# A change to a kernel

A Trainium2 kernel in raw Bass. Each change is traced through the code before it is run; then its result is given, and at the end why.

## The inputs

From the reference program:

~~~python
D_MODEL = 1024
BATCH = 1
SEQ = 1024
DEPTH = 2
POOL_WINDOWS = (2, 4, 8, 16)
N_POOL_GROUPS = 4
POOL_GROUP = D_MODEL // N_POOL_GROUPS
HEAD_DIM = 64
N_HEADS = D_MODEL // HEAD_DIM
N_KV_HEADS = 4
GROUP_SIZE = N_HEADS // N_KV_HEADS
N_BRANCH = 3
CMP_LEN = 32
CMP_STRIDE = 16
CMP_HIDDEN = 4 * HEAD_DIM
SLC_LEN = 64
N_SEL = 4
WINDOW = 256
Q_BLOCK = 128
FORCED_SCORE = 1.0e4
N_BUCKETS = 32
MAX_DISTANCE = 128
D_FF = (7 * D_MODEL) // 2
N_EXPERTS = 8
TOP_K = 2
EPS = 1e-6
NEG = -1e30
TINY = 1e-30
kernel_name = "yoco_pool_nsa_moe_hybrid"
_drawn_inputs = setup_inputs
def setup_inputs(seed: int = 0) -> dict:
    key = jax.random.key(seed)
    ks = iter(jax.random.split(key, 32))
    f32 = jnp.float32
    def nrm(shape, fan_in):
        return jax.random.normal(next(ks), shape, f32) * (fan_in ** -0.5)
    def gain(shape):
        return 1.0 + 0.05 * jax.random.normal(next(ks), shape, f32)
    n_a = DEPTH // 2
    n_b = DEPTH - n_a
    n_dense = (DEPTH + 1) // 2
    n_moe = DEPTH // 2
    HD = N_HEADS * HEAD_DIM
    return {
        "x": jax.random.normal(next(ks), (BATCH, SEQ, D_MODEL), f32),
        "rel_bias": 0.5 * jax.random.normal(next(ks), (N_BUCKETS, N_HEADS), f32),
        "norm_mix": gain((DEPTH, D_MODEL)),
        "norm_ffn": gain((DEPTH, D_MODEL)),
        "pool_w": nrm((n_a, N_POOL_GROUPS, POOL_GROUP, POOL_GROUP), POOL_GROUP),
        "pool_scale": gain((n_a, D_MODEL)),
        "norm_kv": gain((D_MODEL,)),
        "w_kv": nrm((D_MODEL, 2 * N_BRANCH * N_KV_HEADS * HEAD_DIM), D_MODEL),
        "g_k": gain((N_BRANCH, HEAD_DIM)),
        "cmp_pos": 0.1 * jax.random.normal(next(ks), (2, CMP_LEN, HEAD_DIM), f32),
        "cmp_w1": nrm((2, CMP_LEN * HEAD_DIM, CMP_HIDDEN), CMP_LEN * HEAD_DIM),
        "cmp_w2": nrm((2, CMP_HIDDEN, HEAD_DIM), CMP_HIDDEN),
        "w_qg": nrm((n_b, D_MODEL, HD + N_BRANCH * N_HEADS), D_MODEL),
        "g_q": gain((n_b, HEAD_DIM)),
        "w_o": nrm((n_b, HD, D_MODEL), HD),
        "ffn_wg": nrm((n_dense, D_MODEL, D_FF), D_MODEL),
        "ffn_wu": nrm((n_dense, D_MODEL, D_FF), D_MODEL),
        "ffn_wd": nrm((n_dense, D_FF, D_MODEL), D_FF),
        "router": nrm((n_moe, D_MODEL, N_EXPERTS), D_MODEL),
        "moe_wg": nrm((n_moe, N_EXPERTS, D_MODEL, D_FF), D_MODEL),
        "moe_wu": nrm((n_moe, N_EXPERTS, D_MODEL, D_FF), D_MODEL),
        "moe_wd": nrm((n_moe, N_EXPERTS, D_FF, D_MODEL), D_FF),
    }
def setup_inputs(seed=0):
    import zlib
    import numpy as np
    out = dict(_drawn_inputs(seed))
    spreads = {}
    factors = {'norm_kv': 2.702, 'g_k': 4.384, 'g_q': 4.023}
    for name, (base, spread) in spreads.items():
        noise = np.random.default_rng([zlib.crc32(name.encode()), seed]).standard_normal(out[name].shape)
        drawn = base * np.exp(spread * noise) if base else spread * noise
        out[name] = __import__('jax').numpy.asarray(drawn.astype(out[name].dtype))
    for name, factor in factors.items():
        out[name] = (out[name] * factor).astype(out[name].dtype)
    return out
~~~

## The kernel

This version passes the check below. Parts that the changes do not touch are left out, as marked.

~~~python
import concourse.bass as bass
from concourse import mybir
from contextlib import ExitStack, contextmanager
F32, F32R, I32, U32 = mybir.dt.float32, mybir.dt.float32r, mybir.dt.int32, mybir.dt.uint32
ALU, ACT, AX = mybir.AluOpType, mybir.ActivationFunctionType, mybir.AxisListType
SEQ, TILES, EPS = 1024, 8, 1e-6
N_GRP, GRP = 4, 256
N_EXP = 8
N_HEADS, N_KV, DH = 16, 4, 64
N_BUCKETS = 32
NEG, LOWEST = -1e30, -3.0e38
NEAR, CB = 384, 120
VEC = NEAR + 16 * 128
# ... lines 14 to 28 left out
P = 128
# ... lines 30 to 38 left out
def swiglu_jobs(nc, name, wgu, wd, jobs, n_jobs, gather, y_rows, ident, widths):
    with ExitStack() as ctx:
        new_semaphore = ctx.enter_context(phase_semaphores(nc))
        def sb(n, shape, dt=F32):
            return ctx.enter_context(nc.sbuf_tensor(f"{name}_{n}", shape, dt))
        def sem(n):
            return new_semaphore(f"{name}_{n}")
# ... lines 46 to 71 left out
        s_tr, s_tr_hi, s_tr_lo = sem("tr_done"), sem("tr_hi_done"), sem("tr_lo_done")
# ... lines 73 to 108 left out
        def _(pool):
# ... lines 110 to 114 left out
            with pool.Fori(0, job_count(pool)) as j:
# ... lines 116 to 119 left out
                def store(tiles):
                    pool.dma_start(y_rows[:, bass.ds(base, tiles), :], yacc[:, 0:tiles, :]).then_inc(s_stored, 16)
# ... lines 122 to 242 left out
        def _(pe):
# ... lines 244 to 254 left out
            with pe.Fori(0, job_count(pe)) as j:
                def job(tiles):
# ... lines 257 to 269 left out
                    def down(q, b):
# ... lines 271 to 273 left out
                        for u in range(2 * tiles):
# ... lines 275 to 277 left out
                            for a in range(GROUP):
                                rows = slice(t * P, (t + 1) * P)
# ... lines 280 to 303 left out
        self.eng, self.sem, self.base, self.n = eng, sem, base, 0
    def step(self, instruction):
        self.n += 1
        instruction.then_inc(self.sem, 1)
        self.eng.wait_ge(self.sem, self.base + self.n)
# ... lines 309 to 319 left out
def begun(i, n):
    return not isinstance(i, int) or i >= n
def broadcast_rows(vector, n):
    return vector.to_broadcast([P, n])
def pool_mixer(nc, x, gain_mix, gain_ffn, pool_scale, pool_w, bands, x_mid, h_ffn):
    with ExitStack() as ctx:
        new_semaphore = ctx.enter_context(phase_semaphores(nc))
        def sb(n, shape, dt=F32):
            return ctx.enter_context(nc.sbuf_tensor(f"pool_{n}", shape, dt))
        def sem(n):
            return new_semaphore(f"pool_{n}")
# ... lines 331 to 344 left out
        s_const, s_mid_out, s_hf_out = sem("const"), [sem(f"mid_out{s}") for s in range(2)], [sem(f"hf_out{s}") for s in range(2)]
# ... lines 346 to 348 left out
        s_half, s_seen = sem("half"), sem("seen")
# ... lines 350 to 360 left out
            def tile(i, s):
                sp.wait_ge(s_mid, i + 1)
                sp.dma_start(mid_t[bass.ds(i, 1), :, :].rearrange("a p d -> p (a d)"), mid[s][:, :]).then_inc(s_mid_out[s], 16)
                sp.wait_ge(s_hf, i + 1)
                sp.dma_start(h_t[bass.ds(i, 1), :, :].rearrange("a p d -> p (a d)"), hf[s][:, :]).then_inc(s_hf_out[s], 16)
# ... lines 366 to 373 left out
            def tile(i, s):
                chain = Chain(pool, s_pool, i * 2)
                for half in range(2):
                    col = slice(2 * half + s, 2 * half + s + 1)
                    pool.wait_ge(s_sq, i * 2 + half + 1)
                    pool.sem_inc(s_seen, 1)
                    row_rstd(pool, chain, rs[:, col], ss[:, col], D, minus_half[:, :]).then_inc(s_rs, 1)
# ... lines 381 to 387 left out
            def tile(i, s):
                act.wait_ge(s_x[s], (i - s) * 8 + 16)
                if begun(i, 1):
                    act.wait_ge(s_sq, i * 2)
                    act.wait_ge(s_rs, i * 2)
                act.activation(squares[:, :], xt[s][:, :], ACT.Square, accum_out=ss[:, s:s + 1]).then_inc(s_sq, 1)
                act.wait_ge(s_d, i + 1)
                if begun(i, 2):
                    act.wait_ge(s_y, i - 1)
                act.copy(diff[s][:, :, :], d_ps[s][:, :, :]).then_inc(s_diff, 1)
                act.wait_ge(s_mid, i + 1)
                if not isinstance(i, int) or i + 2 < TILES:
                    load(i + 2, s)
                act.wait_ge(s_sq, i * 2 + 1)
                act.activation(squares[:, :], mid[s][:, :], ACT.Square, accum_out=ss[:, 2 + s:3 + s]).then_inc(s_sq, 1)
# ... lines 403 to 406 left out
            def tile(i, s):
                chain = Chain(dve, s_dve, i)
                dve.wait_ge(s_rs, i * 2 + 1)
                if begun(i, 2):
                    dve.wait_ge(s_d, i)
                dve.scalar_tensor_tensor(out=xh[s][:, :], in0=xt[s][:, :], scalar=rs[:, s:s + 1], in1=g_mix[:, :],
                                         op0=ALU.mult, op1=ALU.mult).then_inc(s_xh, 1)
                dve.wait_ge(s_y, i + 1)
                if begun(i, 2):
                    dve.wait_ge(s_mid_out[s], (i - s) * 8)
                    dve.wait_ge(s_hf_out[s], (i - s) * 8)
                chain.step(dve.tensor_tensor(mid[s][:, :], y_ps[s][:, :], g_scale[:, :], ALU.mult))
                dve.tensor_tensor(mid[s][:, :], mid[s][:, :], xt[s][:, :], ALU.add).then_inc(s_mid, 1)
                dve.wait_ge(s_rs, i * 2 + 2)
                dve.wait_ge(s_mid, i + 1)
                dve.scalar_tensor_tensor(out=hf[s][:, :], in0=mid[s][:, :], scalar=rs[:, 2 + s:3 + s], in1=g_ffn[:, :],
                                         op0=ALU.mult, op1=ALU.mult).then_inc(s_hf, 1)
# ... lines 424 to 427 left out
            def tile(i, s):
                pe.wait_ge(s_xh, i + 1)
                if begun(i, 2):
                    pe.wait_ge(s_diff, i - 1)
                for c in range(KT):
                    g = c // 2
                    last = pe.matmul(d_ps[s][:, c, :], xh[s][:, c * P:(c + 1) * P], band[:, 1 if begun(i, 1) else 0, g, :],
                                     start=True, stop=not begun(i, 1))
                    if begun(i, 1):
                        last = pe.matmul(d_ps[s][:, c, :], xh[1 - s][:, c * P:(c + 1) * P], band[:, 2, g, :],
                                         start=False, stop=True)
                last.then_inc(s_d, 1)
                pe.wait_ge(s_diff, i + 1)
                if begun(i, 2):
                    pe.wait_ge(s_mid, i - 1)
                for g in range(N_GRP):
                    for k in range(2):
                        last = pe.matmul(y_ps[s][:, g * GRP:(g + 1) * GRP], diff[s][:, 2 * g + k, :], w[:, g, k, :],
                                         start=(k == 0), stop=(k == 1))
                last.then_inc(s_y, 1)
            pairs(pe, tile)
def add_norm(nc, name, a, b, gain, x_out, h_out, ident, xt_hi=None, xt_lo=None, router=None, logits=None):
    with ExitStack() as ctx:
        new_semaphore = ctx.enter_context(phase_semaphores(nc))
        def sb(n, shape, dt=F32):
            return ctx.enter_context(nc.sbuf_tensor(f"{name}_{n}", shape, dt))
        def sem(n):
            return new_semaphore(f"{name}_{n}")
# ... lines 456 to 469 left out
        s_const, s_half, s_seen = sem("const"), sem("half"), sem("seen")
        s_in = [sem(f"in{s}") for s in range(2)]
        s_out = [sem(f"out{s}") for s in range(2)]
        s_x, s_sq, s_rs, s_pool, s_h, s_t, s_hi, s_lo, s_l = (
# ... lines 474 to 476 left out
        def rows(dram, i):
# ... lines 478 to 484 left out
            def tile(i, s):
                sp.wait_ge(s_x, i + 1)
                sp.dma_start(rows(x_out, i), xt[s][:, :]).then_inc(s_out[s], 16)
                if h_out is not None:
                    sp.wait_ge(s_h, i + 1)
                    sp.dma_start(rows(h_out, i), ht[s][:, :]).then_inc(s_out[s], 16)
# ... lines 491 to 497 left out
            def tile(i, s):
                pool.wait_ge(s_sq, i + 1)
                pool.sem_inc(s_seen, 1)
                chain = Chain(pool, s_pool, i)
                row_rstd(pool, chain, rs[:, s:s + 1], ss[:, s:s + 1], D, minus_half[:, :]).then_inc(s_rs, 1)
            pairs(pool, tile)
        @block.scalar
        def _(act):
# ... lines 506 to 510 left out
            def tile(i, s):
                act.wait_ge(s_x, i + 1)
                if not isinstance(i, int) or i + 2 < TILES:
                    load(i + 2, s)
                if begun(i, 1):
                    act.wait_ge(s_sq, i)
                    act.wait_ge(s_rs, i)
                act.activation(squares[:, :], xt[s][:, :], ACT.Square, accum_out=ss[:, s:s + 1]).then_inc(s_sq, 1)
                act.wait_ge(s_t, i + 1)
                if router is None:
                    act.copy(xt_hi[:, :, bass.ds(i * P, P)], t_ps[s][:, :, :]).then_inc(s_hi, 1)
                else:
                    if begun(i, 2):
                        act.wait_ge(s_l, i - 1)
                    act.copy(hT[s][:, :, :], t_ps[s][:, :, :]).then_inc(s_hi, 1)
            pairs(act, tile)
        @block.vector
        def _(dve):
            if n_const:
                dve.wait_ge(s_const, 16 * n_const)
            def tile(i, s):
                dve.wait_ge(s_in[s], (i - s) * 16 + 32)
                if begun(i, 2):
                    dve.wait_ge(s_out[s], (i - s) * (16 if h_out is not None else 8))
                dve.tensor_tensor(xt[s][:, :], at[s][:, :], bt[s][:, :], ALU.add).then_inc(s_x, 1)
                dve.wait_ge(s_x, i + 1)
                dve.wait_ge(s_rs, i + 1)
                if begun(i, 2):
                    dve.wait_ge(s_t, i - 1)
                if gain is None:
                    dve.tensor_scalar(ht[s][:, :], xt[s][:, :], rs[:, s:s + 1], None, ALU.mult).then_inc(s_h, 1)
                else:
                    dve.scalar_tensor_tensor(out=ht[s][:, :], in0=xt[s][:, :], scalar=rs[:, s:s + 1], in1=g[:, :],
                                             op0=ALU.mult, op1=ALU.mult).then_inc(s_h, 1)
                if router is None:
                    dve.wait_ge(s_hi, i + 1)
                    dve.tensor_tensor(xt_lo[:, :, bass.ds(i * P, P)], t_ps[s][:, :, :], xt_hi[:, :, bass.ds(i * P, P)],
                                      ALU.subtract).then_inc(s_lo, 1)
                else:
                    dve.wait_ge(s_l, i + 1)
                    dve.tensor_copy(logits[:, bass.ds(i, 1), :], l_ps[s][:, :].rearrange("p (a e) -> p a e", a=1)).then_inc(s_lo, 1)
            pairs(dve, tile)
        @block.tensor
        def _(pe):
            if n_const:
                pe.wait_ge(s_const, 16 * n_const)
            def tile(i, s):
                pe.wait_ge(s_h, i + 1)
                if begun(i, 2):
                    pe.wait_ge(s_lo, i - 1)
                for k in range(KT):
                    last = pe.transpose(t_ps[s][:, k, :], ht[s][:, k * P:(k + 1) * P], ident)
                last.then_inc(s_t, 1)
                if router is not None:
                    pe.wait_ge(s_hi, i + 1)
                    for k in range(KT):
                        last = pe.matmul(l_ps[s][:, :], hT[s][:, k, :], r[:, k, :], start=(k == 0), stop=(k == KT - 1))
                    last.then_inc(s_l, 1)
            pairs(pe, tile)
def project(nc, name, xt_hi, xt_lo, w, w_gain, n_chunks, out):
    C = 512
    with ExitStack() as ctx:
        new_semaphore = ctx.enter_context(phase_semaphores(nc))
        def sb(n, shape, dt=F32):
            return ctx.enter_context(nc.sbuf_tensor(f"{name}_{n}", shape, dt))
        def sem(n):
            return new_semaphore(f"{name}_{n}")
        HK = KT // 2
        raw = [sb(f"raw{s}", [P, HK, C]) for s in range(2)]
# ... lines 580 to 584 left out
        s_raw = [sem(f"raw{s}") for s in range(2)]
        s_out = [sem(f"out{s}") for s in range(4)]
        s_gain, s_scaled, s_hi, s_lo, s_first_half, s_ready, s_copied = (
# ... lines 588 to 599 left out
        def _(pool):
            with pool.Fori(0, n_chunks) as c:
                for i in range(TILES):
                    pool.wait_ge(s_copied, c * TILES + (i + 1 + TILES))
                    pool.dma_start(out[i * P:(i + 1) * P, bass.ds(c * C, C)], ot[i % 4][:, :]).then_inc(s_out[i % 4], 16)
            for s in range(4):
                pool.wait_ge(s_out[s], 16 * 2 * n_chunks)
        @block.scalar
        def _(act):
            if w_gain is not None:
                act.wait_ge(s_gain, 16)
            with act.Fori(0, n_chunks) as c:
                for half in range(2):
# ... lines 613 to 624 left out
                    act.copy(w_hi[half][:, :, :], raw[half][:, :, :]).then_inc(s_hi, 1)
        @block.vector
        def _(dve):
            dve.sem_inc(s_lo, 2)
            dve.sem_inc(s_copied, TILES)
            def copy_out(c, i):
                dve.wait_ge(s_ready, c * TILES + (i + 2))
                if begun(c, 1) or i >= 4:
                    dve.wait_ge(s_out[i % 4], c * 32 + 16 * (i // 4))
                dve.tensor_copy(ot[i % 4][:, :], ps[i][:, :]).then_inc(s_copied, 1)
            def split(c, half):
                dve.wait_ge(s_hi, c * 2 + half + 1)
                dve.tensor_tensor(w_lo[half][:, :, :], raw[half][:, :, :], w_hi[half][:, :, :], ALU.subtract).then_inc(s_lo, 1)
# ... lines 638 to 652 left out
        def _(pe):
            pe.sem_inc(s_first_half, 1)
            pe.sem_inc(s_ready, 1)
            with pe.Fori(0, n_chunks) as c:
                for half in range(2):
                    pe.wait_ge(s_lo, c * 2 + half + 3)
                    for i in range(TILES):
                        if half == 0:
                            pe.wait_ge(s_copied, c * TILES + (i + 1))
                        for k in range(HK):
                            kk = half * HK + k
                            rows = slice(i * P, (i + 1) * P)
                            pe.matmul(ps[i][:, :], xt_hi[:, kk, rows], w_hi[half][:, k, :], start=(kk == 0), stop=False)
                            pe.matmul(ps[i][:, :], xt_hi[:, kk, rows], w_lo[half][:, k, :], start=False, stop=False)
                            last = pe.matmul(ps[i][:, :], xt_lo[:, kk, rows], w_hi[half][:, k, :],
                                             start=False, stop=(kk == KT - 1))
                        if half == 1:
# ... lines 670 to 676 stand in the diff
        def sb(n, shape, dt=F32):
            return ctx.enter_context(nc.sbuf_tensor(f"heads_{n}", shape, dt))
        def sem(n):
            return new_semaphore(f"heads_{n}")
        raw = [sb(f"raw{s}", [P, NH, DH]) for s in range(2)]
        squares = sb("squares", [P, NH, DH])
        ss = [sb(f"ss{s}", [P, NH]) for s in range(2)]
# ... lines 684 to 695 stand in the diff
        s_sq, s_ss, s_rs, s_norm, s_hi, s_lo, s_tr, s_out = (
            sem(n) for n in ("sq", "ss", "rs", "norm", "hi", "lo", "tr", "out"))
        block = ctx.enter_context(nc.Block())
        chunks = ((0, 3 * 512, N_HEADS), (N_HEADS, 512, N_KV), (N_HEADS + N_KV, 1024, N_KV))
        @block.sync
        def _(sp):
            sp.dma_start(kg[:, :, :], k_gain.to_broadcast([P, 2 * N_KV * DH]).rearrange("p (h d) -> p h d", d=DH)).then_inc(s_const, 16)
            sp.dma_start(gate_raw[:, :, :], qkv[:, 5 * 512:5 * 512 + 3 * N_HEADS].rearrange("(i p) n -> p i n", p=P)).then_inc(s_gate, 16)
            def tile(i, s):
                if begun(i, 2):
                    sp.wait_ge(s_lo, i - 1)
                for h0, col, n in chunks:
                    sp.dma_start(raw[s][:, h0:h0 + n, :], qkv[bass.ds(i * P, P), col:col + n * DH]
                                 .rearrange("p (h d) -> p h d", d=DH)).then_inc(s_raw[s], 16)
            pairs(sp, tile)
        @block.gpsimd
        def _(pool):
            pool.memset(minus_half[:, :], -0.5).then_inc(s_half, 1)
            pool.wait_ge(s_half, 1)
            def tile(i, s):
                pool.wait_ge(s_ss, i + 1)
                pool.sem_inc(s_seen, 1)
                row_rstd(pool, Chain(pool, s_pool, i), ss[s][:, :], ss[s][:, :], DH, minus_half[:, :]).then_inc(s_rs, 1)
                for half in range(2):
                    pool.wait_ge(s_out, i * 3 + half + 1)
                    pool.dma_start(qt_dram[bass.ds(i * P, P), half * 8 * P:(half + 1) * 8 * P], qt[half][:, :, :].bitcast(F32)
                                   ).then_inc(s_qt_out[half], 16)
            pairs(pool, tile)
            for s in range(2):
                pool.wait_ge(s_qt_out[s], 16 * TILES)
        @block.scalar
# ... lines 727 to 743 stand in the diff
                        act.wait_ge(s_qt_out[half], i * 16)
                    act.copy(qt[half][:, :, :], q_ps[half][:, :, :]).then_inc(s_out, 1)
                act.wait_ge(s_tr, i * 3 + 3)
                for half in range(2):
# ... lines 748 to 754 stand in the diff
            chain = Chain(dve, s_chain, 0)
# ... lines 756 to 773 stand in the diff
        def _(pe):
            def tile(i, s):
                pe.wait_ge(s_lo, i + 1)
                if begun(i, 1):
# ... lines 778 to 793 stand in the diff
        def sb(n, shape, dt=F32):
            return ctx.enter_context(nc.sbuf_tensor(f"cmp_{n}", shape, dt))
        def sem(n):
            return new_semaphore(f"cmp_{n}")
        MP = SEQ // 2
        zrow = [sb(f"zrow{s}", [P, MP // P, N_KV, 2, DH]) for s in range(2)]
        zt = [sb(f"zt{s}", [P, N_KV, MP + 8]) for s in range(2)]
        posT = sb("posT", [P, 2, 16])
        w1s = [sb(f"w1s{s}", [P, 16, 2 * P]) for s in range(2)]
        w2s = sb("w2s", [P, 2, 2, DH])
        blk = [sb(f"blk{s}", [P, N_KV, NBL]) for s in range(2)]
        hidT = [sb(f"hidT{s}", [P, 2, N_KV, NBL]) for s in range(2)]
        kc = sb("kc", [NBL, N_KV, DH])
        sq = sb("sq", [NBL, N_KV, DH])
        ss = sb("ss", [NBL, N_KV])
        minus_half = sb("minus_half", [NBL, N_KV])
        kg = sb("kg", [NBL, DH])
        kst = sb("kst", [NBL, N_KV, 2, DH])
        t_ps = [ctx.enter_context(nc.psum_tensor(f"cmp_t{s}", [P, MP], F32)) for s in range(4)]
        h_ps = [ctx.enter_context(nc.psum_tensor(f"cmp_h{s}", [P, N_KV, NBL], F32)) for s in range(2)]
        o_ps = [ctx.enter_context(nc.psum_tensor(f"cmp_o{s}", [NBL, N_KV, DH], F32)) for s in range(2)]
        s_const, s_z, s_half, s_zero = sem("const"), sem("z"), sem("half"), sem("zero")
# ... lines 816 to 822 stand in the diff
            for z in range(2):
                src = qkv[:, z * 256:(z + 1) * 256].rearrange("(m p l) (g d) -> p m g l d", p=P, l=2, d=DH)
                for m in range(MP // P):
                    for g in range(N_KV):
                        sp.dma_start(zrow[z][:, m, g, :, :], src[:, m, g, :, :]).then_inc(s_z, 16)
            sp.dma_start(posT[:, :, :], pos).then_inc(s_const, 16)
            for z in range(2):
# ... lines 830 to 835 stand in the diff
                pool.memset(zt[z][:, :, MP:MP + 8], 0.0).then_inc(s_zero, 1)
            pool.memset(minus_half[:, :], -0.5).then_inc(s_half, 1)
            pool.wait_ge(s_half, 1)
            pool.wait_ge(s_ss, 1)
            row_rstd(pool, Chain(pool, s_pool, 0), ss[:, :], ss[:, :], DH, minus_half[:, :]).then_inc(s_rs, 1)
        @block.scalar
        def _(act):
            for z in range(2):
                for g in range(N_KV):
                    act.wait_ge(s_tr, z * N_KV + g + 1)
                    act.copy(zt[z][:, g, 0:MP], t_ps[g][:, :]).then_inc(s_zt, 1)
# ... lines 847 to 850 left out
            act.wait_ge(s_norm, 1)
            for a in range(2):
                act.copy(kst[:, :, a, :], kc[:, :, :]).then_inc(s_st, 1)
            act.wait_ge(s_ktr, 1)
            for g in range(N_KV):
                for copy in range(2):
                    act.copy(kct[:, g, copy * NBL:(copy + 1) * NBL], t_ps[g][:, 0:NBL]).then_inc(s_fin, 1)
            act.wait_ge(s_fin, 2 * N_KV)
        @block.vector
        def _(dve):
            dve.wait_ge(s_const, 16 * 6)
            dve.wait_ge(s_zero, 2)
            dve.wait_ge(s_zt, 2 * N_KV)
            for z in range(2):
                for l in range(16):
                    n = z * 16 + l
                    if n >= 2:
                        dve.wait_ge(s_h_step, n - 1)
# ... lines 869 to 878 left out
            chain.step(dve.tensor_tensor(kc[:, :, :], kc[:, :, :],
                                         ss[:, :].rearrange("p (h a) -> p h a", a=1).to_broadcast([NBL, N_KV, DH]), ALU.mult))
            dve.tensor_tensor(kc[:, :, :], kc[:, :, :],
                              kg[:, :].rearrange("p (a d) -> p a d", a=1).to_broadcast([NBL, N_KV, DH]), ALU.mult).then_inc(s_norm, 1)
        @block.tensor
        def _(pe):
            pe.wait_ge(s_z, 16 * 2 * (MP // P) * N_KV)
            for z in range(2):
                for g in range(N_KV):
                    if z == 1:
                        pe.wait_ge(s_zt, g + 1)
                    for m in range(MP // P):
                        last = pe.transpose(t_ps[g][:, m * P:(m + 1) * P], zrow[z][:, m, g, :, :].rearrange("p l d -> p (l d)"), ident)
                    last.then_inc(s_tr, 1)
            for z in range(2):
                for l in range(16):
# ... lines 895 to 902 left out
                    if l < 15:
                        last.then_inc(s_h_step, 1)
                    else:
                        pe.wait_ge(s_h, z * 2 + 2)
                        pe.sem_inc(s_h_step, 1)
            for z in range(2):
                pe.wait_ge(s_hid, z * 2 + 2)
                for g in range(N_KV):
                    for n in range(2):
                        last = pe.matmul(o_ps[z][:, g, :], hidT[z][:, n, g, :], w2s[:, z, n, :], start=(n == 0), stop=(n == 1))
                last.then_inc(s_o, 1)
            pe.wait_ge(s_st, 2)
# ... lines 915 to 921 stand in the diff
        tab = ctx.enter_context(nc.sbuf_tensor("bias_tab", [NB1, N_HEADS], F32))
# ... lines 923 to 947 stand in the diff
            for n, (a, b) in enumerate(spans):
                dve.wait_ge(s_mm, n + 1)
                dve.tensor_copy(vec[:, a:b], ps[n][:, 0:b - a]).then_inc(s_copy, 1)
        @block.tensor
        def _(pe):
            pe.wait_ge(s_in, 32)
            pe.wait_ge(s_neg, 1)
            for n, (a, b) in enumerate(spans):
                pe.matmul(ps[n][:, 0:b - a], tab[:, :], hot[:, a:b], start=True, stop=True).then_inc(s_mm, 1)
def attend(nc, qkv, qt_dram, kt, kct, vc, gates, win, cmpb, sel_const, row_valid, ident, ot_dram):
    with ExitStack() as ctx:
        new_semaphore = ctx.enter_context(phase_semaphores(nc))
        def sb(n, shape, dt=F32):
            return ctx.enter_context(nc.sbuf_tensor(f"att_{n}", shape, dt))
        def sem(n):
            return new_semaphore(f"att_{n}")
        R = N_HEADS // N_KV
        NBL, NSB = 64, 16
        vs, vw = sb("vs", [P, TILES, N_KV * DH]), sb("vw", [P, TILES, N_KV * DH])
        qt = [sb(f"qt{s}", [P, N_HEADS, P], F32R) for s in range(2)]
        p_slc = [sb(f"p_slc{s}", [P, R, SEQ]) for s in range(2)]
        p_win = [sb(f"p_win{s}", [P, R, 3 * P]) for s in range(2)]
        p_cmp = [sb(f"p_cmp{s}", [P, N_HEADS, NBL]) for s in range(2)]
        shares = sb("shares", [P, N_HEADS, NBL])
# ... lines 972 to 974 left out
        mx, neg_max, sums, scale = sb("mx", [P, 8, 2]), sb("neg_max", [P, 8]), sb("sums", [P, 8]), sb("scale", [P, 8])
        c_mx, c_rs = sb("c_mx", [P, N_HEADS]), sb("c_rs", [P, N_HEADS])
        c_scale = [sb(f"c_scale{s}", [P, N_HEADS]) for s in range(2)]
# ... lines 978 to 985 left out
        s_const, s_qt = sem("const"), [sem(f"qt{s}") for s in range(2)]
# ... lines 987 to 990 left out
        s_tr, s_pt_act, s_pt_dve, s_pv, s_oevac = (sem(n) for n in ("tr", "pt_act", "pt_dve", "pv", "oevac"))
        s_chain, s_ot_out = sem("chain"), [sem(f"ot_out{s}") for s in range(2)]
# ... lines 993 to 1016 left out
        def _(sp):
            sp.dma_start(vs[:, :, :], qkv[:, 768:1024].rearrange("(i p) n -> p i n", p=P)).then_inc(s_const, 16)
            sp.dma_start(vw[:, :, :], qkv[:, 1280:1536].rearrange("(i p) n -> p i n", p=P)).then_inc(s_const, 16)
            sp.dma_start(consts[:, :, :], sel_const).then_inc(s_const, 16)
            sp.dma_start(valid[:, :], row_valid).then_inc(s_const, 16)
# ... lines 1022 to 1071 left out
        def _(act):
            def copy_pt(m):
                act.wait_ge(s_tr, m + 1)
                if m >= 4:
                    act.wait_ge(s_pv, m - 3)
                rows = NBL if m in first_pt else P
                act.copy(pt[m % 4][0:rows, :, :], t_ps[m % 2][0:rows, :, :]).then_inc(s_pt_act, 1)
# ... lines 1079 to 1083 left out
            def copy_out(u):
# ... lines 1085 to 1087 left out
                act.copy(ot[u % 2][:, :, :], o_ps[u % 2][:, 0:2 * P].rearrange("p (a q) -> p a q", a=2)).then_inc(s_oevac, 1)
# ... lines 1089 to 1121 left out
        def _(dve):
# ... lines 1123 to 1126 left out
            def copy_pt(m):
# ... lines 1128 to 1130 left out
                rows = NBL if m in first_pt else P
# ... lines 1132 to 1250 left out
        def _(pe):
# ... lines 1252 to 1293 left out
            def values(m):
# ... lines 1295 to 1300 left out
                rows = NBL if branch == "cmp" else P
# ... lines 1302 to 1327 left out
def split_rows(nc, src, xt_hi, xt_lo):
    with ExitStack() as ctx:
        new_semaphore = ctx.enter_context(phase_semaphores(nc))
        raw = [ctx.enter_context(nc.sbuf_tensor(f"split_raw{s}", [P, SEQ], F32)) for s in range(2)]
        s_in = [new_semaphore(f"split_in{s}") for s in range(2)]
        s_hi, s_lo = (new_semaphore(f"split_{n}") for n in ("hi", "lo"))
# ... lines 1334 to 1350 left out
def route(nc, logits, consts, before, token_ids, slots, weights, jobs, slot_tokens):
    E2 = 2 * N_EXP
    NR = MAX_JOBS + 1
    with ExitStack() as ctx:
        new_semaphore = ctx.enter_context(phase_semaphores(nc))
        def sb(n, shape, dt=F32):
            return ctx.enter_context(nc.sbuf_tensor(f"route_{n}", shape, dt))
        def sem(n):
            return new_semaphore(f"route_{n}")
# ... lines 1360 to 1374 left out
        order, square = sb("order", [P, E2]), sb("square", [P, E2, E2])
# ... lines 1376 to 1379 left out
        s_in, s_one, s_both, s_mm, s_chain, s_low, s_exp, s_slots, s_zero, s_zeroed, s_scatter, s_jobs = (
            sem(n) for n in ("in", "one", "both", "mm", "chain", "low", "exp", "slots", "zero", "zeroed", "scatter", "jobs"))
        block = ctx.enter_context(nc.Block())
        def const(name):
# ... lines 1384 to 1416 left out
        def _(dve):
# ... lines 1418 to 1432 left out
            dve.wait_ge(s_in, 48)
# ... lines 1434 to 1438 left out
            dve.tensor_tensor(low[:, :], top[1][:, :], top[0][:, :], ALU.subtract).then_inc(s_low, 1)
# ... lines 1440 to 1443 left out
            dve.wait_ge(s_mm, 2)
# ... lines 1445 to 1480 left out
def combine(nc, x, y, slots, weights, out):
    with ExitStack() as ctx:
        new_semaphore = ctx.enter_context(phase_semaphores(nc))
        S = 3
        xt, y1, y2 = ([ctx.enter_context(nc.sbuf_tensor(f"comb_{n}{s}", [P, D], F32)) for s in range(S)] for n in ("x", "y1", "y2"))
        s_x = [new_semaphore(f"comb_x{s}") for s in range(S)]
        s_y = [new_semaphore(f"comb_y{s}") for s in range(S)]
        s_out = [new_semaphore(f"comb_out{s}") for s in range(S)]
        s_sum = new_semaphore("comb_sum")
        block = ctx.enter_context(nc.Block())
        @block.sync
        def _(sp):
            for i in range(TILES):
                s = i % S
                if i >= S:
                    sp.wait_ge(s_out[s], 16 * (i // S))
# ... lines 1497 to 1518 left out
        def _(act):
            for i in range(TILES):
                s = i % S
                act.wait_ge(s_sum, 2 * i + 2)
                act.dma_start(out[i * P:(i + 1) * P, :], xt[s][:, :]).then_inc(s_out[s], 16)
            for s in range(S):
                act.wait_ge(s_out[s], 16 * len(range(s, TILES, S)))
def trunk(nc, x, onehot, rel_bias, gain_mix0, gain_ffn0, gain_ffn1, pool_w, pool_scale, chunk_gains, w_kvq, k_gains,
# ... lines 1527 to 1531 left out
    qkv = dram("qkv", [SEQ, 6 * 512])
    qt_dram = dram("qt", [SEQ, N_HEADS * P])
    bias_vec = dram("bias_vec_rows", [N_HEADS, VEC])
# ... lines 1535 to 1538 left out
    with ExitStack() as whole:
        def sb(stack, name, shape, dt=F32):
            return stack.enter_context(nc.sbuf_tensor(name, shape, dt))
        ident_t = sb(whole, "ident", [P, P])
        ident = ident_t[:, :]
# ... lines 1544 to 1546 left out
        k_gain_dram = dram("k_gain_dram", [1, (2 * N_KV + 1) * DH])
        with ExitStack() as first:
            gk, gq = (sb(first, n, [1, (2 * N_KV + 1) * DH]) for n in ("gk", "gq"))
            s_ident, s_gains, s_product = (nc.alloc_semaphore(n) for n in ("ident_loaded", "gains_loaded", "gains_product"))
            with nc.Block() as block:
                @block.sync
                def _(sp):
                    sp.dma_start(gk[:, :], k_gains[0:1, :]).then_inc(s_gains, 16)
                    sp.dma_start(gq[:, :], k_gains[1:2, :]).then_inc(s_gains, 16)
                    sp.dma_start(ident, identity).then_inc(s_ident, 16)
                    sp.dma_start(dense_jobs[:, :], ffn_jobs).then_inc(s_ident, 16)
                    sp.wait_ge(s_product, 1)
                    sp.dma_start(k_gain_dram, gk[:, :]).then_inc(s_ident, 16)
# ... lines 1560 to 1564 left out
                def _(act):
                    act.wait_ge(s_zeros, 1)
                    act.dma_start(y_moe.rearrange("(p s) (a d) -> p (s a) d", p=P, a=4),
                                  zeros[:, :].rearrange("p (a d) -> p a d", a=1).to_broadcast([P, 4 * SLOT_TILES, D // 4])
                                  ).then_inc(s_y_zeroed, 16)
                @block.vector
                def _(dve):
# ... lines 1572 to 1577 stand in the diff
                pool.dma_start(stage[:, t, :], h_ffn[bass.ds((base + t) * P, P), :]).then_inc(s_rows, 16)
        swiglu_jobs(nc, "ffn", ffn_wgu, ffn_wd, dense_jobs, SEQ // (CAP * P), dense_rows,
                    y_ffn.rearrange("(s p) d -> p s d", p=P), ident, (CAP,))
        with ExitStack() as att:
            with ExitStack() as proj:
                xt_hi, xt_lo = (sb(proj, f"xt_{n}", [P, KT, SEQ], F32R) for n in ("hi", "lo"))
                add_norm(nc, "kvn", x_mid, y_ffn, None, x1, None, ident, xt_hi, xt_lo)
                project(nc, "kvq", xt_hi, xt_lo, w_kvq, chunk_gains, 6, qkv)
            kt = sb(att, "kt", [P, 2 * N_KV, 2, SEQ], F32R)
            gates = sb(att, "gates", [P, TILES, 3 * N_HEADS])
            kct = sb(att, "kct", [P, N_KV, P])
# ... lines 1589 to 1597 stand in the diff
            split_rows(nc, ot_dram, xt_hi, xt_lo)
            project(nc, "wo", xt_hi, xt_lo, w_o, None, 2, att_out)
        logits = sb(whole, "logits", [P, TILES, N_EXP])
        slots = sb(whole, "slots", [P, 2, TILES], U32)
        weights = sb(whole, "weights", [P, 2, TILES])
        jobs = sb(whole, "jobs", [1, 64], I32)
        add_norm(nc, "moen", x1, att_out, gain_ffn1, x2, h_moe, ident, router=router, logits=logits)
# ... lines 1605 to 1619 left out
        swiglu_jobs(nc, "moe", moe_wgu, moe_wd, jobs, jobs[0:1, JOB_COUNT_AT:JOB_COUNT_AT + 1], expert_rows,
                    y_moe.rearrange("(s p) d -> p s d", p=P), ident, (2, 3, CAP))
        combine(nc, x2, y_moe, slots, weights, out)
_INS = ["x", "onehot", "rel_bias", "gain_mix0", "gain_ffn0", "gain_ffn1", "pool_w", "pool_scale", "chunk_gains", "w_kvq",
        "k_gains", "cmp_pos", "cmp_w1", "cmp_w2", "w_o", "ffn_wgu", "ffn_wd", "router", "moe_wgu", "moe_wd", "bands",
        "identity", "win_mask", "sel_const", "row_valid", "route_const", "before", "token_ids", "ffn_jobs"]
# ... lines 1626 to 1638 left out
        last = N_BUCKETS - 1
# ... lines 1640 to 1718 left out
~~~

## The check

Each version is built for the chip and then run in the instruction-level simulator with its race detector on. The run must end, and the outputs must be finite and agree with the reference within bounds. A version can fail by a data race, a semaphore race, a deadlock, NaN or inf, wrong values, a read of memory that it has not written, or a refusal by the build. The simulator fills memory that was never written with NaN and refuses most reads of bytes that still belong to an earlier tile.

## Change 1, to the kernel above

~~~diff
--- before.py
+++ after.py
@@ -670,7 +670,11 @@
                             last.then_inc(s_ready, 1)
                         if half == 0 and i == TILES - 1:
                             last.then_inc(s_first_half, 1)
-def split_heads(nc, qkv, k_gain, ident, kt, qt_dram, gates):
+def bias_rows(eng, bias_vec, win, rows, done):
+    for q in rows:
+        eng.dma_start(win[q:q + 1, :, P:3 * P], bias_vec[:, 127 - q:127 - q + 2 * P].rearrange("(a h) n -> a h n", a=1)
+                      ).then_inc(done, 16)
+def split_heads(nc, qkv, k_gain, ident, kt, qt_dram, gates, bias_vec, win):
     NH = N_HEADS + 2 * N_KV
     with ExitStack() as ctx:
         new_semaphore = ctx.enter_context(phase_semaphores(nc))
@@ -684,12 +688,12 @@
         minus_half = sb("minus_half", [P, NH])
         kg = sb("kg", [P, 2 * N_KV, DH])
         gate_raw = sb("gate_raw", [P, TILES, 3 * N_HEADS])
-        qst = sb("qst", [P, N_HEADS, 2, DH], F32R)
-        kst = sb("kst", [P, 2 * N_KV, 4, DH], F32R)
+        qst = [sb(f"qst{s}", [P, N_HEADS, 2, DH], F32R) for s in range(2)]
+        kst = [sb(f"kst{s}", [P, 2 * N_KV, 4, DH], F32R) for s in range(2)]
         qt = [sb(f"qt{s}", [P, N_HEADS // 2, P], F32R) for s in range(2)]
         q_ps = [ctx.enter_context(nc.psum_tensor(f"heads_q{s}", [P, 8, P], F32)) for s in range(2)]
         k_ps = [ctx.enter_context(nc.psum_tensor(f"heads_k{s}", [P, 8, P], F32)) for s in range(2)]
-        s_const, s_half, s_seen = sem("const"), sem("half"), sem("seen")
+        s_const, s_half, s_seen, s_bias = sem("const"), sem("half"), sem("seen"), sem("bias")
         s_raw = [sem(f"raw{s}") for s in range(2)]
         s_qt_out = [sem(f"qt_out{s}") for s in range(2)]
         s_gate, s_gate_exp, s_chain, s_pool = sem("gate"), sem("gate_exp"), sem("chain"), sem("pool")
@@ -727,17 +731,12 @@
         def _(act):
             act.wait_ge(s_gate, 16)
             act.activation(gate_raw[:, :, :], gate_raw[:, :, :], ACT.Exp, scale=-1.0).then_inc(s_gate_exp, 1)
-            def tile(i, s):
+            def square(i, s):
                 act.wait_ge(s_raw[s], (i - s) * 24 + 48)
                 if begun(i, 1):
                     act.wait_ge(s_ss, i)
                 act.activation(squares[:, :, :], raw[s][:, :, :], ACT.Square).then_inc(s_sq, 1)
-                act.wait_ge(s_norm, i + 1)
-                if begun(i, 1):
-                    act.wait_ge(s_tr, i * 3)
-                act.copy(qst[:, :, 0, :], raw[s][:, 0:N_HEADS, :]).then_inc(s_hi, 1)
-                act.copy(kst[:, :, 0, :], raw[s][:, N_HEADS:NH, :]).then_inc(s_hi, 1)
-                act.copy(kst[:, :, 1, :], raw[s][:, N_HEADS:NH, :]).then_inc(s_hi, 1)
+            def store(i, s):
                 for half in range(2):
                     act.wait_ge(s_tr, i * 3 + half + 1)
                     if begun(i, 1):
@@ -748,7 +747,22 @@
                     last = act.copy(kt[:, half * 4:half * 4 + 4, :, bass.ds(i * P, P)],
                                     k_ps[half][:, :, :].rearrange("p (h l) t -> p h l t", l=2))
                 last.then_inc(s_out, 1)
+            square(0, 0)
+            bias_rows(act, bias_vec, win, range(P // 2), s_bias)
+            def tile(i, s):
+                if not isinstance(i, int) or i + 1 < TILES:
+                    square(i + 1, 1 - s)
+                act.wait_ge(s_norm, i + 1)
+                if begun(i, 2):
+                    act.wait_ge(s_tr, i * 3 - 3)
+                act.copy(qst[s][:, :, 0, :], raw[s][:, 0:N_HEADS, :]).then_inc(s_hi, 1)
+                act.copy(kst[s][:, :, 0, :], raw[s][:, N_HEADS:NH, :]).then_inc(s_hi, 1)
+                act.copy(kst[s][:, :, 1, :], raw[s][:, N_HEADS:NH, :]).then_inc(s_hi, 1)
+                if begun(i, 1):
+                    store(i - 1, 1 - s)
             pairs(act, tile)
+            store(TILES - 1, 1)
+            act.wait_ge(s_bias, 16 * (P // 2))
         @block.vector
         def _(dve):
             dve.wait_ge(s_gate_exp, 1)
@@ -756,18 +770,22 @@
             chain.step(dve.tensor_scalar(gate_raw[:, :, :], gate_raw[:, :, :], 1.0, None, ALU.add))
             chain.step(dve.reciprocal(gates[:, :, :], gate_raw[:, :, :]))
             dve.wait_ge(s_const, 16)
-            def tile(i, s):
+            def sums(i, s):
                 dve.wait_ge(s_sq, i + 1)
                 dve.tensor_reduce(ss[s][:, :], squares[:, :, :], AX.X, ALU.add).then_inc(s_ss, 1)
+            sums(0, 0)
+            def tile(i, s):
                 dve.wait_ge(s_rs, i + 1)
                 chain = Chain(dve, s_chain, i * 2 + 2)
                 chain.step(dve.tensor_tensor(raw[s][:, :, :], raw[s][:, :, :],
                                              ss[s][:, :].rearrange("p (h a) -> p h a", a=1).to_broadcast([P, NH, DH]), ALU.mult))
                 dve.tensor_tensor(raw[s][:, N_HEADS:NH, :], raw[s][:, N_HEADS:NH, :], kg[:, :, :], ALU.mult).then_inc(s_norm, 1)
+                if not isinstance(i, int) or i + 1 < TILES:
+                    sums(i + 1, 1 - s)
                 dve.wait_ge(s_hi, i * 3 + 3)
-                dve.tensor_tensor(qst[:, :, 1, :], raw[s][:, 0:N_HEADS, :], qst[:, :, 0, :], ALU.subtract)
-                dve.tensor_tensor(kst[:, :, 2, :], raw[s][:, N_HEADS:NH, :], kst[:, :, 0, :], ALU.subtract)
-                chain.step(dve.tensor_tensor(kst[:, :, 3, :], raw[s][:, N_HEADS:NH, :], kst[:, :, 0, :], ALU.subtract))
+                dve.tensor_tensor(qst[s][:, :, 1, :], raw[s][:, 0:N_HEADS, :], qst[s][:, :, 0, :], ALU.subtract)
+                dve.tensor_tensor(kst[s][:, :, 2, :], raw[s][:, N_HEADS:NH, :], kst[s][:, :, 0, :], ALU.subtract)
+                chain.step(dve.tensor_tensor(kst[s][:, :, 3, :], raw[s][:, N_HEADS:NH, :], kst[s][:, :, 0, :], ALU.subtract))
                 dve.sem_inc(s_lo, 1)
             pairs(dve, tile)
         @block.tensor
@@ -778,16 +796,16 @@
                     pe.wait_ge(s_out, i * 3)
                 for half in range(2):
                     for h in range(8):
-                        last = pe.transpose(q_ps[half][:, h, :], qst[:, half * 8 + h, :, :].rearrange("p a d -> p (a d)").bitcast(F32), ident)
+                        last = pe.transpose(q_ps[half][:, h, :], qst[s][:, half * 8 + h, :, :].rearrange("p a d -> p (a d)").bitcast(F32), ident)
                     last.then_inc(s_tr, 1)
                 for half in range(2):
                     for h in range(4):
                         for hl in range(2):
                             last = pe.transpose(k_ps[half][:, h * 2 + hl, :],
-                                                kst[:, half * 4 + h, hl * 2:hl * 2 + 2, :].rearrange("p a d -> p (a d)").bitcast(F32), ident)
+                                                kst[s][:, half * 4 + h, hl * 2:hl * 2 + 2, :].rearrange("p a d -> p (a d)").bitcast(F32), ident)
                 last.then_inc(s_tr, 1)
             pairs(pe, tile)
-def compress_keys(nc, qkv, pos, w1, w2, kc_gain, ident, kct, vc):
+def compress_keys(nc, qkv, pos, w1, w2, kc_gain, ident, kct, vc, bias_vec, win, win_mask, cmpb):
     NBL = 64
     with ExitStack() as ctx:
         new_semaphore = ctx.enter_context(phase_semaphores(nc))
@@ -816,7 +834,7 @@
         s_tr, s_zt, s_blk, s_h, s_hid, s_o, s_fin = (sem(n) for n in ("tr", "zt", "blk", "h", "hid", "o", "fin"))
         s_chain, s_pool, s_ss, s_rs, s_norm, s_st, s_ktr = (
             sem(n) for n in ("chain", "pool", "ss", "rs", "norm", "st", "ktr"))
-        s_h_step = sem("h_step")
+        s_h_step, s_bias = sem("h_step"), sem("bias")
         block = ctx.enter_context(nc.Block())
         @block.sync
         def _(sp):
@@ -830,6 +848,12 @@
                 sp.dma_start(w1s[z][:, :, :], w1[z].rearrange("(l p) n -> p l n", p=P)).then_inc(s_const, 16)
                 sp.dma_start(w2s[:, z, :, :], w2[z].rearrange("(k p) n -> p k n", p=P)).then_inc(s_const, 16)
             sp.dma_start(kg[:, :], kc_gain.to_broadcast([NBL, DH])).then_inc(s_const, 16)
+            bias_rows(sp, bias_vec, win, range(P // 2, P), s_bias)
+            sp.dma_start(win[:, :, 0:P], win_mask.rearrange("p (a n) -> p a n", a=1).to_broadcast([P, N_HEADS, P])).then_inc(s_bias, 16)
+            phases = bias_vec[:, NEAR:VEC].rearrange("h (r m) -> r h m", r=16)
+            for a in range(8):
+                sp.dma_start(cmpb[16 * a:16 * a + 16, :, :], phases[:, :, 7 - a:7 - a + CB]).then_inc(s_bias, 16)
+            sp.wait_ge(s_bias, 16 * (P // 2 + 9))
         @block.gpsimd
         def _(pool):
             for z in range(2):
@@ -915,7 +939,7 @@
             for g in range(N_KV):
                 last = pe.transpose(t_ps[g][:, 0:NBL], kst[:, g, :, :].rearrange("p a d -> p (a d)"), ident[0:NBL, 0:NBL])
             last.then_inc(s_ktr, 1)
-def bias_tables(nc, rel_bias, onehot, win_mask, vec_dram, win, cmpb):
+def bias_vectors(nc, rel_bias, onehot, vec_dram):
     NB1 = N_BUCKETS + 1
     with ExitStack() as ctx:
         new_semaphore = ctx.enter_context(phase_semaphores(nc))
@@ -923,25 +947,16 @@
         hot = ctx.enter_context(nc.sbuf_tensor("bias_hot", [NB1, VEC], F32))
         vec = ctx.enter_context(nc.sbuf_tensor("bias_vec", [N_HEADS, VEC], F32))
         ps = [ctx.enter_context(nc.psum_tensor(f"bias_ps{b}", [N_HEADS, 512], F32)) for b in range(5)]
-        s_in, s_neg, s_mm, s_copy, s_vec, s_out = (
-            new_semaphore(f"bias_{n}") for n in ("in", "neg", "mm", "copy", "vec", "out"))
+        s_in, s_neg, s_mm, s_copy, s_vec = (new_semaphore(f"bias_{n}") for n in ("in", "neg", "mm", "copy", "vec"))
         block = ctx.enter_context(nc.Block())
         spans = [(a, min(a + 512, VEC)) for a in range(0, VEC, 512)]
         @block.sync
         def _(sp):
             sp.dma_start(tab[0:N_BUCKETS, :], rel_bias).then_inc(s_in, 16)
             sp.dma_start(hot[:, :], onehot).then_inc(s_in, 16)
-            sp.dma_start(win[:, :, 0:P], win_mask.rearrange("p (a n) -> p a n", a=1).to_broadcast([P, N_HEADS, P])).then_inc(s_out, 16)
             sp.wait_ge(s_copy, len(spans))
             sp.dma_start(vec_dram, vec[:, :]).then_inc(s_vec, 16)
             sp.wait_ge(s_vec, 16)
-            for q in range(P):
-                sp.dma_start(win[q:q + 1, :, P:3 * P], vec_dram[:, 127 - q:127 - q + 2 * P].rearrange("(a h) n -> a h n", a=1)
-                             ).then_inc(s_out, 16)
-            phases = vec_dram[:, NEAR:VEC].rearrange("h (r m) -> r h m", r=16)
-            for a in range(8):
-                sp.dma_start(cmpb[16 * a:16 * a + 16, :, :], phases[:, :, 7 - a:7 - a + CB]).then_inc(s_out, 16)
-            sp.wait_ge(s_out, 16 * (P + 9))
         @block.vector
         def _(dve):
             dve.memset(tab[N_BUCKETS:NB1, :], NEG).then_inc(s_neg, 1)
@@ -1572,6 +1587,7 @@
                     dve.wait_ge(s_gains, 32)
                     dve.scalar_tensor_tensor(out=gk[:, :], in0=gk[:, :], scalar=DH ** -0.5, in1=gq[:, :],
                                              op0=ALU.mult, op1=ALU.mult).then_inc(s_product, 1)
+        bias_vectors(nc, rel_bias, onehot, bias_vec)
         pool_mixer(nc, x, gain_mix0, gain_ffn0, pool_scale, pool_w, bands, x_mid, h_ffn)
         def dense_rows(pool, j, base, stage, ids, s_ids, s_rows):
             for t in range(CAP):
@@ -1589,9 +1605,9 @@
             vc = sb(att, "vc", [P // 2, N_KV, DH])
             win = sb(att, "win", [P, N_HEADS, 3 * P])
             cmpb = sb(att, "cmpb", [P, N_HEADS, CB])
-            split_heads(nc, qkv, k_gain_dram[:, 0:2 * N_KV * DH], ident, kt, qt_dram, gates)
-            compress_keys(nc, qkv, cmp_pos, cmp_w1, cmp_w2, k_gain_dram[:, 2 * N_KV * DH:(2 * N_KV + 1) * DH], ident, kct, vc)
-            bias_tables(nc, rel_bias, onehot, win_mask, bias_vec, win, cmpb)
+            split_heads(nc, qkv, k_gain_dram[:, 0:2 * N_KV * DH], ident, kt, qt_dram, gates, bias_vec, win)
+            compress_keys(nc, qkv, cmp_pos, cmp_w1, cmp_w2, k_gain_dram[:, 2 * N_KV * DH:(2 * N_KV + 1) * DH], ident, kct, vc,
+                          bias_vec, win, win_mask, cmpb)
             attend(nc, qkv, qt_dram, kt, kct, vc, gates, win, cmpb, sel_const, row_valid, ident, ot_dram)
         with ExitStack() as proj:
             xt_hi, xt_lo = (sb(proj, f"ot_{n}", [P, KT, SEQ], F32R) for n in ("hi", "lo"))
~~~

### Trace

1. The diff, hunk by hunk.
   - New `bias_rows`: one DMA per row `q`, from `bias_vec` in DRAM into `win[q:q+1, :, P:3*P]`, +16 on `done`. `split_heads` gains `bias_vec, win`.
   - `split_heads` buffers: `qst` and `kst` become pairs indexed by `s`; new `s_bias`.
   - ACT: the old `tile` becomes `square(i, s)`, the hi copies and `store(i, s)`. `square(0, 0)` and 64 bias DMAs come before the loop. `tile(i)` runs square i+1, the copies of i, then store i-1; `store(7, 1)` and a wait on `s_bias` follow.
   - DVE: `sums` is split off, and sums i+1 runs between norm i and lo i.
   - PE: transposes read `qst[s]`, `kst[s]`.
   - `compress_keys`: SP loads win rows 64..127, the win mask and `cmpb`, with its own `s_bias`.
   - `bias_tables` becomes `bias_vectors`, leaving only the vector in DRAM; win/cmpb loads and `s_out` are removed.
   - `trunk`: `bias_vectors` is called before `pool_mixer`; calls are updated.

2. Who writes `bias_vec` before `bias_rows` reads it? `bias_vectors` runs two phases before attention, and its SP does `sp.dma_start(vec_dram, vec[:, :]).then_inc(s_vec, 16)` then `sp.wait_ge(s_vec, 16)`. The full 16 means that the data has landed. The slice for q=0 is 127..382 and for q=127 is 0..255, both inside VEC = 2432. The order holds, and `rel_bias` and `onehot` are kernel inputs.

3. Are all parts of `win` and `cmpb` covered and awaited? ACT loads 64 rows and waits 16*64. SP loads 64 rows, one mask and eight `cmpb` blocks, 73 DMAs, and waits `16 * (P // 2 + 9)` = 16*73. Row ranges 0..63 and 64..127 with columns 128..383 do not overlap; the mask takes columns 0..127. The counts agree.

4. Space: qst is 16*2*64*4 = 8 KiB and kst 8*4*64*4 = 8 KiB, so the growth is 16 KiB. Named long-lived tensors are about 100 KiB (kt 64, win 24, cmpb 7.5, the rest small), and the heads buffers about 62 KiB. That is far below the roughly 208 KiB usable.

5. `squares` has one buffer. Can square 1 overwrite it while sums 0 reads it? `square` keeps `if begun(i, 1): act.wait_ge(s_ss, i)`; square 1 waits `s_ss >= 1`, which sums 0 sets. Sums 1 waits `s_sq >= 2`. At a middle trip, square 4 waits `s_ss >= 4`, set by sums 3. This is ordered both ways.

6. `ss[1-s]`: sums 2 in DVE tile 1 writes `ss[0]`. Its last reader is norm 0's first `tensor_tensor`, completed by `chain.step` in tile 0. Pool's writes to it precede `s_rs` = 1, which DVE waited for. No overlap there.

7. `raw` reload: SP loads tile 2 into `raw[0]` after `s_lo >= 1`. DVE raises s_lo after the lo subtractions of tile 0, which wait `s_hi >= 3`, so the ACT copies are finished. ACT's square 2 in tile 1 therefore needs lo 0, which needs norm 0, sums 1 and the hi copies of ACT tile 0. ACT tile 0 is square 1, `s_norm >= 1`, copies: all precede tile 1. This part of the order can advance. `s_raw[0]` for tile 2 is waited at 2*24+48 = 96, the sum of six DMAs, which fits.

8. `qst[s]` reuse: the copies of tile 2 into `qst[0]` wait `s_tr >= 2*3-3 = 3`, the three increments of PE tile 0. The DVE writes of lo 2 wait `s_hi >= 9`, behind those copies. Double buffering is guarded.

9. Moving `store` later affects whoever waits on `s_out`. There are two such waiters: PE, with `pe.wait_ge(s_out, i * 3)`, and Pool, whose body the diff does not touch:
   `pool.wait_ge(s_ss, i + 1)` ... `row_rstd(...).then_inc(s_rs, 1)`, then for each half `pool.wait_ge(s_out, i * 3 + half + 1)` and the `qt_dram` DMA.
   Does Pool reach `row_rstd` of tile 1 before it needs store 0?

10. By hand, first trips.
    - ACT: square 0 gives s_sq=1. DVE: sums 0 gives s_ss=1. Pool tile 0: row_rstd gives s_rs=1, then Pool stops at `s_out >= 1`.
    - DVE tile 0: `s_rs >= 1` passes, norm gives s_norm=1; it then waits for square 1.
    - ACT tile 0: square 1 gives s_sq=2; `s_norm >= 1` passes; three copies give s_hi=3. `begun(0, 1)` is false, so no store runs.
    - DVE: sums 1 gives s_ss=2; lo 0 gives s_lo=1. DVE tile 1 then stops at `dve.wait_ge(s_rs, 2)`.
    - PE tile 0: transposes raise s_tr to 3. PE tile 1 waits for `s_lo >= 2`.
    - SP loads tile 2 after s_lo=1. ACT tile 1: square 2 waits `s_ss >= 2`, passes, and gives s_sq=3. ACT then stops at `act.wait_ge(s_norm, 2)`. Store 0 stands after this wait, at the end of `tile`.

11. The cycle: ACT needs s_norm=2, from norm 1 on DVE. DVE needs s_rs=2, from `row_rstd` in Pool tile 1. Pool is in tile 0 and needs s_out=1, from `store(0, 0)`, which ACT issues only after s_norm=2. No one can move.

12. Could another line raise one of the three? `s_out` is incremented only in `store`: the two qt copies and the last kt copy. `s_rs` is incremented only by Pool's `row_rstd`, `s_norm` only by DVE's second multiply. The ACT and DVE bodies are shown whole in the diff and the printed lines, with no head-start `sem_inc` on these semaphores. `pairs` is left out, but each engine must run its own tiles in order for the existing counts to hold, and a wait in an engine's program holds what follows it. The printed `tile` bodies suffice.

13. Before the change ACT performed the stores of tile i inside tile i, before anything of tile i+1, so Pool's wait was met by work that needed only `s_norm = i+1`. The new order delays the store by one norm, while Pool still blocks the next `rs` behind it.

14. Remaining place: the 64 bias DMAs sit on ACT's queue before tile 0. They need no semaphore from the other engines, so they only cost time. The last `store(7, 1)` and the `s_bias` wait are never reached.

15. Weighing: data order, counts and space in the new loads hold. The cycle of step 11 does not depend on timing; it closes in the first two tiles of `split_heads` on every schedule. No race is found earlier. The forecast is that the run stops with ACT, DVE and Pool waiting on each other.

Verdict before the run: it deadlocks (chance of passing: 2 in 100).

### Result

The version deadlocked.

~~~text
DeadlockException: Deadlock detected!
simulate(): machine quiescent with 18 timeline(s) still parked — deadlock:
  core 0 I-19479: parked on SemWait { wait: SyncWait { sync_type: semaphore, id: 122, ant_name: Some("heads_lo"), wait_mode: sem_ge_reg, wait_value: None, wait_reg: Some("SP_tmp_3575") }, receive_overhead_ns: 0 }
  core 0 I-3641: parked on SemWait { wait: SyncWait { sync_type: semaphore, id: 124, ant_name: Some("heads_out"), wait_mode: sem_ge_imm, wait_value: Some(1), wait_reg: None }, receive_overhead_ns: 8 }
  core 0 I-3817: parked on SemWait { wait: SyncWait { sync_type: semaphore, id: 120, ant_name: Some("heads_norm"), wait_mode: sem_ge_imm, wait_value: Some(2), wait_reg: None }, receive_overhead_ns: 8 }
  core 0 I-3998: parked on SemWait { wait: SyncWait { sync_type: semaphore, id: 119, ant_name: Some("heads_rs"), wait_mode: sem_ge_imm, wait_value: Some(2), wait_reg: None }, receive_overhead_ns: 7 }
[cut]
~~~

## Trying a fix

Step 11 found this cycle: `heads_out` >= 1 is Pool's wait, `heads_norm` >= 2 ACT's, `heads_rs` >= 2 DVE's; the message is cut after these. A repair can free `row_rstd` i+1 from store i; reordering Pool keeps ACT's delayed `store`, which hoisting it would give up.

~~~diff
--- before.py
+++ after.py
@@ -717,8 +717,12 @@
             pool.memset(minus_half[:, :], -0.5).then_inc(s_half, 1)
             pool.wait_ge(s_half, 1)
-            def tile(i, s):
+            def rstd(i, s):
                 pool.wait_ge(s_ss, i + 1)
                 pool.sem_inc(s_seen, 1)
                 row_rstd(pool, Chain(pool, s_pool, i), ss[s][:, :], ss[s][:, :], DH, minus_half[:, :]).then_inc(s_rs, 1)
+            rstd(0, 0)
+            def tile(i, s):
+                if not isinstance(i, int) or i + 1 < TILES:
+                    rstd(i + 1, 1 - s)
                 for half in range(2):
                     pool.wait_ge(s_out, i * 3 + half + 1)
~~~

Pool now raises `s_rs` to i+2 before it waits for store i. That needs sums i+1, which DVE issues after norm i, and from tile 1 on, behind Pool's own earlier waits, store i-1, which ACT runs after norm i without needing norm i+1, so norm i+1 and then store i can follow. `ss[1 - s]` is written after `s_ss` and read after `s_rs`; the totals stay at eight per semaphore. The remaining risk is a second fault hidden behind the deadlock, in the later tiles or the moved bias loads, or a left-out detail of `pairs`. Chance of passing: 86 in 100.

The patched version passed the check.

The run confirms that with `rstd(i + 1, 1 - s)` ahead of the store wait every tile completes; the patched version was not run on a chip. It cures the fault and leaves the change's ACT, DVE and PE bodies and its bias loads as they are. The pass does not test the moved bias loads alone.

"the totals stay at eight per semaphore" holds for `s_ss`, `s_rs` and `s_seen`, but not for every semaphore: `s_out` ends at 24. "raises `s_rs` to i+2" holds up to tile 6; tile 7 has no next `rstd`, and `s_rs` ends at 8. "would give up" overstates: ahead of the norm wait, `store(i - 1)` would still run a tile late.

## Why change 1 failed

The deciding rule comes from the code: in each engine's program a wait holds everything that follows it, so a wait must not stand ahead of what its own increment depends on.

The passing kernel had the same Pool body, but there ACT stored tile i inside tile i, with no need of norm i+1.

A chip should hang too, by inference; the Trainium skill's page on debugging hangs lists an unsatisfiable set of semaphore waits as a usual cause.

The trace in hindsight. Steps 10 and 11 decided it, and the run bears them out.

Step 13 is false in "work that needed only `s_norm = i+1`": the old stores also waited `act.wait_ge(s_tr, i * 3 + half + 1)`, hence on PE and `s_lo`, and later trips waited on `s_qt_out`. What they did not need was norm i+1, so the conclusion stands.

Step 12 rested on `pairs`, which is left out; the message's waits agree with the tile order assumed. Step 2 is false in "two phases before attention": in `trunk`, `pool_mixer`, `swiglu_jobs`, `add_norm` and `project` all stand between `bias_vectors` and `split_heads`. The order that the step concludes still holds. The pass of the patched version supports the conclusions of steps 2 to 8 in the simulator.

To carry over. When an increment is moved behind another wait in its engine's program, list every wait on that increment and check that nothing which the other wait depends on, directly or through further engines, stands after one of them.
